# A change to a kernel

A Trainium2 kernel in Tile. Each change is traced through the code before it is run; then its result is given, and at the end why.

## The inputs

From the reference program:

~~~python
D_MODEL = 1024
BATCH = 1
SEQ = 2048
DEPTH = 1
POOL_WINDOWS = (2, 4, 8, 16)
POOL_GROUPS = len(POOL_WINDOWS)
POOL_GROUP_DIM = D_MODEL // 8
POOL_WIDTH = POOL_GROUPS * POOL_GROUP_DIM
HGRN_HEAD_DIM = 128
HGRN_HEADS = D_MODEL // HGRN_HEAD_DIM
HGRN_WIDTH = HGRN_HEADS * HGRN_HEAD_DIM
CHUNK = 64
NORM_EPS = 1e-6
IN_SIZES = (POOL_WIDTH, POOL_WIDTH, HGRN_WIDTH, HGRN_WIDTH, HGRN_WIDTH, HGRN_WIDTH, D_MODEL, D_MODEL)
IN_WIDTH = sum(IN_SIZES)
kernel_name = "hybrid_pool_hgrn2_gated_block"
_drawn_inputs = setup_inputs
def setup_inputs(seed: int = 0) -> dict:
    key = jax.random.key(seed)
    ks = jax.random.split(key, 16)
    L, D = DEPTH, D_MODEL
    nrm = jax.random.normal
    return {
        "x": nrm(ks[0], (BATCH, SEQ, D), jnp.float32),
        "c": nrm(ks[1], (BATCH, D), jnp.float32),
        "w_ada": nrm(ks[2], (L, D, 3 * D), jnp.float32) * (0.5 * D ** -0.5),
        "b_ada": nrm(ks[3], (L, 3 * D), jnp.float32) * 0.02,
        "g_pre": 1.0 + 0.02 * nrm(ks[4], (L, D), jnp.float32),
        "g_post": 1.0 + 0.02 * nrm(ks[5], (L, D), jnp.float32),
        "w_in": nrm(ks[6], (L, D, IN_WIDTH), jnp.float32) * D ** -0.5,
        "pool_w": nrm(ks[7], (L, POOL_GROUPS, POOL_GROUP_DIM, POOL_GROUP_DIM), jnp.float32) * POOL_GROUP_DIM ** -0.5,
        "pool_scale": 1.0 + 0.02 * nrm(ks[8], (L, POOL_WIDTH), jnp.float32),
        "lb_logits": nrm(ks[9], (L, HGRN_WIDTH), jnp.float32),
        "hgrn_norm_g": 1.0 + 0.02 * nrm(ks[10], (L, HGRN_HEAD_DIM), jnp.float32),
        "w_pool_o": nrm(ks[11], (L, POOL_WIDTH, D), jnp.float32) * POOL_WIDTH ** -0.5,
        "w_hgrn_o": nrm(ks[12], (L, HGRN_WIDTH, D), jnp.float32) * HGRN_WIDTH ** -0.5,
        "w_out": nrm(ks[13], (L, D, D), jnp.float32) * D ** -0.5,
    }
def setup_inputs(seed=0):
    import zlib
    import numpy as np
    out = dict(_drawn_inputs(seed))
    spreads = {}
    factors = {'g_pre': 6.838, 'g_post': 22.411, 'pool_scale': 26.62, 'hgrn_norm_g': 64.0}
    for name, (base, spread) in spreads.items():
        noise = np.random.default_rng([zlib.crc32(name.encode()), seed]).standard_normal(out[name].shape)
        drawn = base * np.exp(spread * noise) if base else spread * noise
        out[name] = __import__('jax').numpy.asarray(drawn.astype(out[name].dtype))
    for name, factor in factors.items():
        out[name] = (out[name] * factor).astype(out[name].dtype)
    return out
~~~

## The kernel

This version passes the check below. Parts that the changes do not touch are left out, as marked.

~~~python
from contextlib import ExitStack, nullcontext
import numpy as np
import concourse.bass as bass
import concourse.tile as tile
from concourse import mybir
from concourse._compat import with_exitstack
F32 = mybir.dt.float32
F32R = mybir.dt.float32r
BF16 = mybir.dt.bfloat16
U8 = mybir.dt.uint8
I32 = mybir.dt.int32
AF = mybir.ActivationFunctionType
ALU = mybir.AluOpType
AX = mybir.AxisListType
MUL, ADD, SUB, MAX, MIN = ALU.mult, ALU.add, ALU.subtract, ALU.max, ALU.min
P = 128
SEQ = 2048
D = 1024
T = 512
NT = T // P
NB = T // 32
NPASS = SEQ // 1024
KT = D // P
NH = 8
NG = 4
WINDOWS = (2, 4, 8, 16)
HALO = 16
EPS = 1e-6
O_PV, O_PG, O_Q, O_F, O_I, O_G, O_MP, O_MH = 0, 512, 1024, 2048, 3072, 4096, 5120, 6144
LOOK = 4
MASK_W = P + 2 * 64 + 5 * NT * 64
NU = 76
GAP = 5
FAST_V, FAST_Y = True, True
ORDER_IN = ("x0", "x1", "h0", "h1", "x2", "h2", "h3", "x3", "h4", "h5", "h6", "h7")
KINDS = (("m", "gp"), ("gp", "m"))
def _constants():
    s = np.arange(P)[:, None]
    t = np.arange(P)[None, :]
    def odd(h):
        return np.array([i for i in range(P) if (i // h) % 2 == 1])
    cols = []
    def add(full, idx, reps=NT):
        m = full[:, idx] if idx is not None else full
        cols.append(np.tile(m, (1, reps)))
# ... lines 46 to 60 left out
def tile_block(ctx: ExitStack, tc: tile.TileContext, x, c, w_ada, b_ada, g_pre, g_post, w_in,
# ... lines 62 to 64 left out
    V, A, G, PE, SP = nc.vector, nc.scalar, nc.gpsimd, nc.tensor, nc.sync
# ... lines 66 to 68 left out
    cst = ctx.enter_context(tc.tile_pool(name="cst", bufs=1))
    wrp = ctx.enter_context(tc.tile_pool(name="wrp", bufs=7))
    wp = ctx.enter_context(tc.tile_pool(name="wp", bufs=LOOK))
    up = ctx.enter_context(tc.tile_pool(name="up", bufs=NU))
    vp = ctx.enter_context(tc.tile_pool(name="vp", bufs=2))
    qp = ctx.enter_context(tc.tile_pool(name="qp", bufs=5))
    sp = ctx.enter_context(tc.tile_pool(name="sp", bufs=4))
    dp = ctx.enter_context(tc.tile_pool(name="dp", bufs=1, space=bass.MemoryType.DRAM))
    pj = ctx.enter_context(tc.tile_pool(name="pj", bufs=4, space=bass.MemoryType.PSUM))
    ph = ctx.enter_context(tc.tile_pool(name="ph", bufs=1, space=bass.MemoryType.PSUM))
    px = ctx.enter_context(tc.tile_pool(name="px", bufs=2, space=bass.MemoryType.PSUM))
    def utile(name, dt=F32):
        return up.tile([P, T], dt, tag="u", name=name)
    def dram(name, shape):
        return dp.tile(shape, F32, name=name, tag=name)
    def after(ins):
        return tc.issue_after(ins.ins) if ins is not None else nullcontext()
# ... lines 86 to 90 left out
    def store(key, dst, src):
        last["st"] = SP.dma_start(dst, src)
    def gated(dst, src, key=None):
        with after(last["st"]):
            return SP.dma_start(dst, src)
    def later(dst, src):
        with after(last["whl"]):
            return gated(dst, src)
    ident = cst.tile([P, P], F32, name="ident")
# ... lines 100 to 110 left out
    mask = cst.tile([P, MASK_W], U8, name="mask")
    icnt = cst.tile([P, NG * HALO], F32, name="icnt")
    def const_setup():
        for o in range(0, MASK_W, T):
            w = min(T, MASK_W - o)
            mi = utile(f"mask_i{o}", I32)
            SP.dma_start(mi[:, 0:w], mask_d[:, o:o + w])
            G.tensor_copy(mask[:, o:o + w], mi[:, 0:w])
        SP.dma_start(icnt, icnt_d)
    pst = px.tile([P, T], F32, tag="px", name="pst")
    PE.transpose(pst[:, 0:48], rows, ident[0:48, 0:48])
    vec = cst.tile([P, 48], F32, name="vec")
    V.tensor_copy(vec, pst[:, 0:48])
    def col(nm, i=None):
        a, b = idx[nm]
        return vec[:, a:b] if i is None else vec[:, a + i:a + i + 1]
    small = cst.tile([P, 64], F32, name="small")
# ... lines 128 to 139 left out
    mh = cst.tile([P, 8], F32, name="mh")
# ... lines 141 to 145 left out
    def split(src32, hi, lo, e=None):
        return A.copy(hi, src32), (e or V).tensor_tensor(lo, src32, hi.bitcast(F32), op=SUB)
    def raw_load(name, srcs):
        raw = wrp.tile([P, T], F32, tag="wr", name=f"wr{name}")
        SP.dma_start(raw if srcs[1] is None else raw.rearrange("p (k n) -> p k n", n=srcs[1]), srcs[0])
        return raw
    def item_tile(name):
        return wp.tile([P, 2 * T], F32R, tag="whl", name=f"whl{name}")
    def item_split(name, raw):
        w = item_tile(name)
        split(raw, w[:, 0:T], w[:, T:2 * T])
        return w
    def keep(key, w, again):
        if again:
            scr[key] = dram("scr_" + "_".join(map(str, key)), [P, 2 * T])
            store(key, scr[key], w.bitcast(F32))
    def again(key, name):
        w = item_tile(name)
        last["whl"] = SP.dma_start(w.bitcast(F32), scr[key])
        return w
    def plain_item(key, src):
        def make():
            name = f"{len(ready)}"
            return [item_split(name, early.pop(key) if key in early else raw_load(name, (src, None)))]
        items.append((1, make, None))
    def quad_items(key, oa, ob, keep_it):
        def make():
# ... lines 173 to 176 left out
            def ld(nm, o, half):
                r[nm] = raw_load(f"{base}{nm}", (w_quad[o // P, half], None))
            def one(i, nm):
                w = item_split(f"{base + i}", r[nm])
                keep((key, i), w, keep_it)
                return w
            def f0():
                if key in made:
                    r["11"], r["12"] = made.pop(key)
                else:
                    ld("11", oa, 0)
                ld("21", ob, 0)
                ld("22", ob, 1)
                if "12" not in r:
                    ld("12", oa, 1)
                return one(0, "11")
            def f1():
                r["s1"] = wrp.tile([P, T], F32, tag="wr", name=f"wr{base}s1")
                V.tensor_tensor(r["s1"], r["21"], r["22"], op=ADD)
                return one(1, "s1")
            def f2():
                V.tensor_tensor(r["21"], r["11"], r["21"], op=SUB)
                V.tensor_tensor(r["11"], r["s1"], r["11"], op=SUB)
                return one(2, "11")
            def f3():
                w = one(3, "12")
                V.tensor_tensor(r["12"], r["12"], r["11"], op=SUB)
                return w
# ... lines 205 to 207 left out
    def flush_due():
        while due:
            store("due", *due.pop(0))
    def factor_step(steps):
        flush_due()
        once(steps)
# ... lines 214 to 217 left out
            def ld(i=i, r=r):
                for nm, k, z in (("11", 0, 0), ("21", 0, 1), ("12", 1, 0), ("22", 1, 1)):
                    r[nm] = utile(f"ra{key}{i}{nm}")
                    SP.dma_start(r[nm], src[(2 * i + k) * P:(2 * i + k + 1) * P, z * T:(z + 1) * T])
            def put(f, nm, i=i, r=r):
                if f in whole:
                    scr[key, f, i] = dram(f"scr_{key}_{f}_{i}", [P, T])
                    due.append((scr[key, f, i], r[nm]))
                    return
                w = [utile(f"rf{key}{f}{i}{z}", F32R) for z in range(2)]
                split(r[nm], w[0], w[1])
                scr[key, f, i] = dram(f"scr_{key}_{f}_{i}", [P, 2 * T])
                for z in range(2):
                    due.append((scr[key, f, i][:, z * T:(z + 1) * T], w[z].bitcast(F32)))
            def sub(o, a, b, r=r):
                tt(r[o], r[a], r[b], op=SUB)
            def sums(r=r, i=i):
                r["s1"] = utile(f"rs{key}{i}")
                tt(r["s1"], r["21"], r["22"], op=ADD)
# ... lines 237 to 266 left out
    def more():
        return pending or state["prep"] < len(items)
    def take(look=LOOK):
        i = state["use"]
        if outs and i - outs[0][0] > 3:
            store("out", *outs.pop(0)[1:])
        state["use"] = i + 1
        while len(ready) < i + look and more():
            prep()
        w = ready[i]
        ready[i] = None
        return w if isinstance(w, tuple) else (w[:, 0:T], w[:, T:2 * T])
    line = {"on": False, "it": None}
    def mm(o, l, r, start, stop):
        with after(line["it"] if line["on"] else None):
            line["it"] = PE.matmul(o, lhsT=l, rhs=r, start=start, stop=stop, skip_group_check=True)
        return line["it"]
    def turn(o, i):
        with after(line["it"] if line["on"] else None):
            line["it"] = PE.transpose(o, i, ident)
    def three(ps, w, rhs, start, stop):
        hi, lo = w
        n = len(rhs)
        for k in range(n):
            wh, wl = hi[:, k * P:(k + 1) * P], lo[:, k * P:(k + 1) * P]
            rh, rl = rhs[k]
            mm(ps, wh, rh, start and k == 0, False)
            mm(ps, wh, rl, False, False)
            mm(ps, wl, rh, False, stop and k == n - 1)
    def bank(name):
        return pj.tile([P, T], F32, tag="pj", name=name)
    psa = [ph.tile([P, T], F32, tag=f"ph{i}", name=f"psa{i}") for i in range(2)]
    def side(name, i):
        if i < 2:
            return ph.tile([P, T], F32, tag=f"ph{i}", name=name)
        return px.tile([P, T], F32, tag="px", name=name)
    shv = cst.tile([P, 8], F32, name="shv")
    scv = cst.tile([P, 8], F32, name="scv")
    def ada_load(q):
        parts = []
        for kk in range(KT):
            wa = utile(f"wa{q}_{kk}")
            SP.dma_start(wa.rearrange("p (w n) -> p w n", w=2),
                         w_ada[kk * P:(kk + 1) * P, 0:2 * D].rearrange("p (w n) -> p w n", w=2)
                         [:, :, q * 256:(q + 1) * 256])
            parts.append(wa)
        return parts
    cz = cst.tile([P, KT, 32], F32, name="cz")
# ... lines 315 to 317 left out
    def ada_mul(q):
        for kk in range(KT):
            o = psa[1][32 * (kk % 4):32 * (kk % 4) + 32, :]
            it = PE.matmul(o, lhsT=cz[:, kk, :], rhs=parts[q][kk], start=kk < 4, stop=kk >= 4, skip_group_check=True)
        sums[q] = utile(f"ar{q}")
        behind["ar"] = A.copy(sums[q], psa[1])
        return it
    def ada_done(q):
        r = sums.pop(q)
        for j in range(4):
            it = PE.transpose(psa[0][:, j * P:(j + 1) * P], r[:, j * P:(j + 1) * P], ident)
        v = small[:, 56:60]
        V.tensor_reduce(v, psa[0].rearrange("p (j a b) -> p j a b", j=4, b=32)[:, :, :, 0], axis=AX.X, op=ADD)
        sl = slice(q * 2, q * 2 + 2)
        V.tensor_tensor(shv[:, sl], v[:, 0:2], col("bsh")[:, sl], op=ADD)
        V.tensor_tensor(scv[:, sl], v[:, 2:4], col("bsc")[:, sl], op=ADD)
        iv = V.scalar_tensor_tensor(scv[:, sl], scv[:, sl], 1.0, col("gpre")[:, sl], op0=ADD, op1=MUL)
        return it, iv
    pwt = cst.tile([P, NG * P], F32, name="pwt")
    def poolw_setup():
        SP.dma_start(pwt.rearrange("p (g d) -> p g d", d=P), pool_w.rearrange("g c d -> c g d"))
    def pv_load(g):
        wt = [utile(f"pvt{g}_{z}") for z in range(2)]
        for z in range(2):
            SP.dma_start(wt[z], w_pv_t[g * P:(g + 1) * P, z * T:(z + 1) * T])
        return wt
    def pv_merge(g, wt):
        out = []
        for half in range(2):
            ps = px.tile([P, T], F32, tag="px", name=f"pvm{g}_{half}")
            for i in range(4):
                k = 2 * i + half
                mm(ps[:, i * P:(i + 1) * P], wt[k // 4][:, (k % 4) * P:(k % 4 + 1) * P],
                   pwt[:, g * P:(g + 1) * P], True, True)
            raw = wrp.tile([P, T], F32, tag="wr", name=f"wrpv{g}_{half}")
            A.copy(raw, ps)
            out.append(raw)
        made["gp", 2 * g] = out
    ggd = dram("ggd", [2, P, T])
    gsum, gpart = {}, {}
    def gate_steps():
        def ld(n, q):
            gpart[n, q] = []
            for kk in (2 * q, 2 * q + 1):
                wa = utile(f"wg{n}_{kk}")
                later(wa, w_ada[kk * P:(kk + 1) * P, 2 * D + n * T:2 * D + (n + 1) * T])
                gpart[n, q].append((kk, wa))
        def add(n, q):
            for kk, wa in gpart.pop((n, q)):
                V.scalar_tensor_tensor(gsum[n], wa, cact[:, kk:kk + 1], gsum[n], op0=MUL, op1=ADD)
        return ([lambda z=z: ld(z // 4, z % 4) for z in range(8)], [lambda z=z: add(z // 4, z % 4) for z in range(8)])
    def gate_bias(n):
        gsum[n] = utile(f"gacc{n}")
        G.memset(gsum[n], 0.0)
        gated(gsum[n][0:1, :], b_ada[0:1, 2 * D + n * T:2 * D + (n + 1) * T])
    def gate_rows(n):
        gp = utile(f"gp{n}")
        gated(gp, g_post[0:1, n * T:(n + 1) * T].broadcast_to([P, T]))
        return gp
    def gate_sum(n):
        pg = bank(f"pgate{n}")
        g = gsum[n]
        mm(pg, one128, g, True, True)
        A.copy(g, pg)
    def gate_out(n, gp):
        V.tensor_tensor(gp, gp, gsum.pop(n), op=MUL)
        store("gg", ggd[n], gp)
    S = [cst.tile([P, P], F32, name=f"S{h}") for h in range(NH)]
    for h in range(NH):
        G.memset(S[h], 0.0)
    PT = [cst.tile([P, NT, P], F32, name=f"PT{i}") for i in range(2)]
    for i in range(2):
        G.memset(PT[i], 0.0)
    halo = cst.tile([P, NG, HALO], F32, name="halo")
    G.memset(halo, 0.0)
    rst = cst.tile([P, SEQ // P], F32, name="rst")
    def v2(ap, n):
        return ap.rearrange("p (a b) -> p a b", b=n)
    def bc(ap, n):
        return ap.unsqueeze(2).broadcast_to([P, ap.shape[1], n])
    def tt(o, a, b, op=MUL, e=None):
        return (e or V).tensor_tensor(o, a, b, op=op)
    def xsq(tok, xs):
        s2 = sp.tile([P, 2], F32, tag="xss", name=f"xss{tok}")
        for n in range(2):
            jx = sp.tile([P, T], BF16, tag="jx", name=f"jx{tok}_{n}", bufs=1)
            A.activation(jx, xs[n], AF.Square, scale=1.0 / 32, accum_out=s2[:, n:n + 1])
        r = rst[:, tok:tok + 1]
        G.tensor_scalar(r, s2[:, 0:1], s2[:, 1:2], EPS, op0=ADD, op1=ADD)
        tt(r, r, mh[:, 0:1], op=ALU.pow, e=G)
        return r
    def x_rows(tok, load):
        xs = [utile(f"x{tok}_{n}") for n in range(2)]
        for n in range(2):
            load(xs[n], x[tok * P:(tok + 1) * P, n * T:(n + 1) * T])
        return xs
    def x_first(cx, xss):
# ... lines 415 to 420 left out
        pts += [px.tile([P, T], F32, tag="px", name=f"xT{k}") for k in (4, 5)] + [psa[0]]
# ... lines 422 to 429 left out
    def x_turn(xss, k, tk, pt_):
        PE.transpose(pt_[:, tk * P:(tk + 1) * P], xss[tk][k // 4][:, (k % 4) * P:(k % 4 + 1) * P], ident)
    def x_turned(cx, k, pt_, on_act):
        h32 = cx["h32"][0, k] = utile(f"h32_0_0_{k}")
        return A.copy(h32, pt_) if on_act else V.tensor_copy(h32, pt_)
    def x_last(cx, xss):
        pt_ = px.tile([P, T], F32, tag="px", name="xT7")
        for tk in range(NT):
            x_turn(xss, KT - 1, tk, pt_)
        x_turned(cx, KT - 1, pt_, False)
    one128 = cst.tile([P, P], F32, name="one128")
    G.memset(one128, 1.0)
    def r_row(p, t, cx):
        pr = px.tile([P, T], F32, tag="px", name=f"pr{p}_{t}") if p == 0 else bank(f"pr{p}_{t}")
        dg = utile(f"dg{p}_{t}")
        for tk in range(NT):
            tok = p * 8 + t * NT + tk
            sl = slice(tk * P, (tk + 1) * P)
            V.tensor_scalar(dg[:, sl], ident, rst[:, tok:tok + 1], None, op0=MUL)
            mm(pr[:, sl], one128, dg[:, sl], tk == 0, True)
        r = utile(f"rr{p}_{t}")
        A.copy(r, pr)
        cx["rr"][t] = r
    def xt_load(p, t, k, cx, load):
        xt = utile(f"h32_{p}_{t}_{k}")
        load(xt, x_t[k * P:(k + 1) * P, (2 * p + t) * T:(2 * p + t + 1) * T])
        cx["h32"][t, k] = xt
    def x_stats(tok):
        xsq(tok, x_rows(tok, gated))
    def x_cols(p, t, i, cx):
        cs = []
        for half in range(2):
            xc = utile(f"xc{p}_{t}_{i}_{half}")
            v = xc.rearrange("p (a n) -> p a n", n=256)
            tok = p * 8 + t * NT + half * 2
            gated(v, x[tok * P:(tok + 2) * P, i * 256:(i + 1) * 256].rearrange("(a p) n -> p a n", p=P))
            for a in range(2):
                V.tensor_scalar(v[:, a, :], v[:, a, :], rst[:, tok + a:tok + a + 1], None, op0=MUL)
            cs.append(v)
        cx["xc"][t, i] = cs
    def h_scale(t, k, cx):
        src = cx["h32"][t, k]
        tt(src, src, cx["rr"][t])
        A.activation(src, src, AF.Identity, bias=shv[:, k:k + 1], scale=scv[:, k:k + 1])
    def h_in(p, t, k, cx):
# ... lines 475 to 478 left out
        else:
            src = px.tile([P, T], F32, tag="px", name=f"xT{p}_{t}_{k}")
# ... lines 481 to 488 left out
    def part(p, nm, i, src, cx):
        hi, lo = utile(f"h{nm}{p}_{i}", F32R), utile(f"l{nm}{p}_{i}", F32R)
        cx["mv"][nm, i] = (hi, lo)
        return split(src, hi, lo)
# ... lines 493 to 503 left out
    def quad(name, cx, got, tick):
        mv = cx["mv"]
        def prod(ps, nm, start):
            three(ps, take(), [mv[nm, i] for i in range(4)], start, True)
        def snap(ps, nm):
            o = utile(f"{nm}{name}")
            A.copy(o, ps)
            return o
        a, b = bank("pa" + name), bank("pb" + name)
        prod(a, "B11", True)
        A.copy(b, a)
        e = bank("pe" + name)
        prod(e, "T1", True)
        s5 = snap(e, "c22")
        tick()
        prod(a, "T2", False)
        u2 = snap(a, "c12")
        tick()
        prod(b, "B21", False)
        got(0, 0, b)
        tick()
        prod(a, "T3", False)
        tt(s5, a, s5, op=ADD)
        got(1, 1, s5)
        tick()
        prod(e, "B22", False)
        tt(u2, e, u2, op=ADD)
        got(0, 1, u2)
        tick()
        prod(a, "T4", False)
        got(1, 0, a)
        tick()
    gens = [0]
    def f_got(p, h, t, u, cx):
        F = utile(f"F{p}_{h}_{t}") if t == 0 else u
        A.activation(F, u, AF.Sigmoid)
        cx["F"][h, t] = F
    def q_got(p, h, t, u, cx):
        sg = utile(f"sq{p}_{h}_{t}")
        A.activation(sg, u, AF.Sigmoid)
        tt(sg, u, sg)
        cx["Q"][h, t] = sg
    def hgrn(p, h, t, cx):
        n = f"{p}_{h}_{t}"
        F, Q = cx["F"].pop((h, t)), cx["Q"].pop((h, t))
        A.activation(F, F, AF.Identity, bias=lb[:, h:h + 1], scale=oml[:, h:h + 1])
        V.tensor_scalar(F, F, 1e-30, None, op0=MAX)
        QR = qp.tile([P, NB, 48], F32, tag="qr", name="QR" + n)
        A.copy(QR[:, :, 0:32], Q.rearrange("p (c t) -> p c t", t=32))
        K = utile("K" + n)
        A.activation(K, F, AF.Identity, bias=1.0, scale=-1.0)
        tt(Q, Q, F)
        yield
        TT = utile("TT" + n)
        Tb = {1: F}
        o = 0
        for hh in (1, 2, 4, 8, 16, 32, 64):
            w = T // (2 * hh)
            a = v2(Tb[hh], 2)
            Tb[2 * hh] = TT[:, o:o + w]
            o += w
            tt(Tb[2 * hh], a[:, :, 0], a[:, :, 1])
        yield
        pt = PT[gens[0] % 2]
        s48 = psa[gens[0] % 2].rearrange("p (c w) -> p c w", c=NT)
        gens[0] += 1
        vh = cx["V"][h]
        def te(hh, i):
            return v2(Tb[hh], 2)[:, :, i]
        def vv(cc):
            return vh[:, t * NT + cc, :]
        def kup(hh):
            a = v2(K, 2 * hh)[:, :, 0:hh]
            tt(a, a, bc(te(hh, 1), hh))
        def qup(hh):
            a = v2(Q, 2 * hh)[:, :, hh:2 * hh]
            tt(a, a, bc(te(hh, 0), hh))
        moff = [0]
        def put(dst, src):
            w = src.shape[2]
            if len(dst.shape) == 3:
                m = mask[:, moff[0]:moff[0] + 4 * w].rearrange("p (a b) -> p a b", b=w)
                moff[0] += 4 * w
                shp = [P, NT, 4, w]
                V.copy_predicated(dst.rearrange("p (c a) b -> p c a b", c=NT), m.unsqueeze(1).broadcast_to(shp),
                                  src.unsqueeze(2).broadcast_to(shp))
                return
            a, b = dst.shape[2:]
            m = mask[:, moff[0]:moff[0] + NB * w].rearrange("p (c q a b) -> p c q a b", c=NT, q=4, b=b)
            moff[0] += NB * w
            V.copy_predicated(dst.rearrange("p (c q) a b -> p c q a b", c=NT), m,
                              src.rearrange("p c (a b) -> p c a b", b=b).unsqueeze(2)
                              .broadcast_to([P, NT, 4, a, b]))
        def blk(ap, b, hh):
            r = ap.rearrange("p (b a w) -> p b a w", b=b, w=2 * hh)[:, :, :, hh:2 * hh]
            return r[:, :, 0, :] if T // b == 2 * hh else r
        def sub(X, i, w, hh):
            r = X[:, :, i * w:(i + 1) * w]
            return r if hh == w else r.rearrange("p b (a w) -> p b a w", w=hh)
        def bcb(ap, b, hh):
            r = ap.rearrange("p (b a) -> p b a", b=b)
            if r.shape[2] == 1:
                return r.broadcast_to([P, b, hh])
            return r.unsqueeze(3).broadcast_to([P, b, r.shape[2], hh])
        ptf = pt.rearrange("p c t -> p (c t)")
        def scores(X):
            for i in range(NB):
                r0 = (i % 4) * 32
                mm(s48[r0:r0 + 32, i // 4, 0:48], K[:, i * 32:(i + 1) * 32], X[:, i, :], True, True)
        def build(hh, b, w):
            X = qp.tile([P, b, 3 * w], F32, tag="qr", name=f"X{hh}_{n}")
            A.copy(sub(X, 0, w, hh), blk(Q, b, hh))
            qup(hh)
            qo = blk(Q, b, 2 * hh)
            A.copy(sub(X, 1, w, 2 * hh), qo)
            tq = Tb[hh].rearrange("p (a b) -> p a b", b=4)
            xr = sub(X, 2, w, 2 * hh)
            tt(xr, qo, bcb(tq[:, :, 1], b, 2 * hh))
            tt(qo, xr, bcb(tq[:, :, 0], b, 2 * hh))
            return X
        A.copy(sub(QR, 2, 16, 1), blk(Q, NB, 1))
        qup(1)
        yield
        yield
        scores(QR)
        put(ptf.rearrange("p (b w) -> p b w", w=32), s48[:, :, 0:32])
        put(blk(ptf, NB, 1), s48[:, :, 32:48])
        kup(1)
        X = build(2, NB, 16)
        for _ in range(GAP - 1):
            yield
        for hh in (2, 8):
            scores(X)
            put(blk(ptf, NB, hh), s48[:, :, 0:16])
            put(blk(ptf, NB, 2 * hh), s48[:, :, 16:32])
            put(blk(ptf, NB, 2 * hh), s48[:, :, 32:48])
            kup(hh)
            kup(2 * hh)
            if hh == 2:
                X = build(8, NB, 16)
            else:
                X = qp.tile([P, T], F32, tag="qr", name=f"X32_{n}")
                x32 = X[:, 0:T // 2].rearrange("p (b w) -> p b w", w=32)
                A.copy(x32, blk(Q, NB // 2, 32))
                qup(32)
                x64 = X[:, T // 2:T].rearrange("p (b w) -> p b w", w=64)
                tq = Tb[32].rearrange("p (a b) -> p a b", b=4)
                q64 = blk(Q, NT, 64)
                tt(x64, q64, bc(tq[:, :, 1], 64))
            for _ in range(GAP):
                yield
        s64 = s48
        for cc in range(NT):
            o = cc * P
            mm(s64[0:32, cc, 0:32], K[:, o:o + 32], x32[:, 2 * cc, :], True, True)
            mm(s64[32:64, cc, 32:96], K[:, o + 32:o + 64], Q[:, o + 64:o + P], True, True)
            mm(s64[64:96, cc, 0:32], K[:, o + 64:o + 96], x32[:, 2 * cc + 1, :], True, True)
            mm(s64[0:32, cc, 32:96], K[:, o:o + 32], x64[:, cc, :], True, True)
        A.copy(pt[0:64, :, 64:128], s64[0:64, :, 32:96])
        A.copy(pt[0:32, :, 32:64], s64[0:32, :, 0:32])
        A.copy(pt[64:96, :, 96:128], s64[64:96, :, 0:32])
        kup(32)
        kup(64)
        tt(q64, x64, bc(tq[:, :, 0], 64))
        yield
        yield
        pk = px.tile([P, T], F32, tag="px", name="pk" + n)
        for cc in range(NT):
            turn(pk[:, cc * P:(cc + 1) * P], K[:, cc * P:(cc + 1) * P])
        KS = utile("KS" + n)
        A.copy(KS, pk)
        yield
        yield
        pd = px.tile([P, NT, P], F32, tag="px", name="pd" + n)
        for cc in range(NT):
            mm(pd[:, cc, :], KS[:, cc * P:(cc + 1) * P], vv(cc), True, True)
        SC = utile("SC" + n)
        sts = [S[h]]
        for cc in range(NT):
            nxt = SC[:, cc * P:(cc + 1) * P]
            V.scalar_tensor_tensor(nxt, sts[-1], Tb[128][:, cc:cc + 1], pd[:, cc, :], op0=MUL, op1=ADD)
            sts.append(nxt)
        yield
        yield
        yield
        po = px.tile([P, NT, P], F32, tag="px", name="po" + n)
        for cc in range(NT):
            mm(po[:, cc, :], pt[:, cc, :], vv(cc), True, False)
            mm(po[:, cc, :], Q[:, cc * P:(cc + 1) * P], sts[cc], False, True)
        A.copy(S[h], sts[NT])
        ss = sp.tile([P, NT], F32, tag="ss", name="ss" + n)
        for cc in range(NT):
            junk = sp.tile([P, T], BF16, tag="jx", name=f"junk{cc}_{n}", bufs=1)
            A.activation(junk[:, 0:P], po[:, cc, :], AF.Square, accum_out=ss[:, cc:cc + 1])
        G.tensor_scalar(ss, ss, 1.0 / P, EPS, op0=MUL, op1=ADD)
        tt(ss, ss, mh[:, 0:NT], op=ALU.pow, e=G)
        yield
        yield
        on = utile("on" + n)
        for cc in range(NT):
            A.activation(on[:, cc * P:(cc + 1) * P], po[:, cc, :], AF.Copy, scale=ss[:, cc:cc + 1])
        yield
        yield
        pot = px.tile([P, T], F32, tag="px", name="pot" + n)
        for cc in range(NT):
            turn(pot[:, cc * P:(cc + 1) * P], on[:, cc * P:(cc + 1) * P])
        og = cx["G"].pop((h, t))
        V.scalar_tensor_tensor(og, pot, col("ng"), og, op0=MUL, op1=MUL)
        two_out("G", p, h, t, og, cx, h == NH - 1)
        yield
    def pv_got(p, g, t, u, cx):
        n = f"{p}_{g}_{t}"
        w = WINDOWS[g]
        PV = qp.tile([P, HALO + T], F32, tag="qr", name="PV" + n)
        A.copy(PV[:, 0:HALO], halo[:, g, :])
        A.copy(PV[:, HALO:], u)
        A.copy(halo[:, g, :], PV[:, T:T + HALO])
        cur, lo = PV, 0
        sh = 1
        while sh < w:
            nx = qp.tile([P, HALO + T], F32, tag="qr", name=f"W{sh}_{n}")
            lo += sh
            tt(nx[:, lo:], cur[:, lo:], cur[:, lo - sh:HALO + T - sh], op=ADD)
            cur = nx
            sh *= 2
        pm = utile("pm" + n)
        V.scalar_tensor_tensor(pm, cur[:, HALO:], 1.0 / w, PV[:, HALO:], op0=MUL, op1=SUB)
        if p == 0 and t == 0:
            e0 = pm[:, 0:HALO]
            tt(e0, cur[:, HALO:2 * HALO], icnt[:, g * HALO:(g + 1) * HALO])
            tt(e0, e0, PV[:, HALO:2 * HALO], op=SUB)
        cx["pw"][g, t] = pm
    def pg_got(p, g, t, u, cx):
        n = f"{p}_{g}_{t}"
        sg = utile("spg" + n)
        A.activation(sg, u, AF.Sigmoid)
        tt(sg, u, sg)
        V.scalar_tensor_tensor(sg, cx["pw"].pop((g, t)), col("psc", g), sg, op0=MUL, op1=MUL)
        two_out("P", p, g, t, sg, cx, g == NG - 1)
    def g_got(p, h, t, u, cx):
        sg = utile(f"sgg{p}_{h}_{t}")
        A.activation(sg, u, AF.Sigmoid)
        tt(sg, u, sg)
        cx["G"][h, t] = sg
    def m_got(p, j, row, t, u, cx):
        s = utile(f"sgm{p}_{j}_{row}") if t == 0 else u
        A.activation(s, u, AF.Sigmoid)
        last["st"] = A.dma_start(cx["Sd"][j, row][:, t, :], s)
    def v_job(p, t, grp, q, cx, hook=None):
        if q == 0:
            cx["psV"] = [bank(f"psV{p}_{t}_{grp}_{tk}") for tk in range(NT)]
        pss = cx["psV"]
        it = None
        first = p == 0 and t == 0 and grp == 0
        def mul(k, w, tk, short=False):
            hh, hl = cx["mv"][("B11", "B21", "B12", "B22")[2 * t + k % 2], k // 2]
            xh, xl = hh[:, tk * P:(tk + 1) * P], hl[:, tk * P:(tk + 1) * P]
            mm(pss[tk], xh, w[0], k == 0, False)
            im = mm(pss[tk], xh, w[1], False, False)
            return im if short else mm(pss[tk], xl, w[0], False, k == KT - 1)
        if q < 3:
            for k2 in range(2):
                w = take(2 if first else LOOK)
                with after(it):
                    for tk in range(NT):
                        im = mul(2 * q + k2, w, tk, first and q + k2 == 0)
                    if first and q + k2 == 0:
                        for tk in range(NT):
                            im = mm(pss[tk], cx["mv"]["B11", 0][1][:, tk * P:(tk + 1) * P], w[0], False, False)
                if hook is not None:
                    it = hook(2 * q + k2, im)
            return
        ws = [take(), take(LOOK - 1)]
        for tk in range(NT):
            for k2 in range(2):
                mul(2 * q + k2, ws[k2], tk)
            vt = utile(f"V{p}_{t}_{grp}_{tk}")
            A.copy(vt, pss[tk])
            store("Vd", cx["Vd"][:, t * NT + tk, grp * T:(grp + 1) * T], vt)
    def v_head(p, h, cx):
        vt = vp.tile([P, 8, P], F32, tag="v", name=f"V{p}_{h}")
        gated(vt, cx["Vd"][:, :, h * P:(h + 1) * P], "Vd")
        cx["V"][h] = vt
    def rows7(name, mv, got, step, whole=(), swap=False):
        sd = [side(f"rx{name}B{tk}", tk) for tk in range(NT)]
        acc, s, w_ = [], [], []
        def done(nm, tk, ps):
            if nm == "B11":
                acc.append(bank(f"ra{name}{tk}"))
                A.copy(acc[tk], ps)
            elif nm == "B21":
                got(0, 0, tk, ps)
            elif nm == "T1":
                s.append(utile(f"rs{name}{tk}"))
                A.copy(s[tk], ps)
            elif nm == "T2":
                w_.append(utile(f"rw{name}{tk}"))
                A.copy(w_[tk], ps)
            elif nm == "T3":
                tt(s[tk], ps, s[tk], op=ADD)
                got(1, 1, tk, s[tk])
            elif nm == "B22":
                tt(w_[tk], ps, w_[tk], op=ADD)
                got(0, 1, tk, w_[tk])
            else:
                got(1, 0, tk, ps)
        for nm in ("B11", "B21", "T1", "T2", "T3", "B22", "T4"):
            ps = acc
            if nm == "T1":
                sd = [side(f"rx{name}T{tk}", tk) for tk in range(NT)]
            if nm in ("B11", "B21", "T1", "B22"):
                ps = sd
            def mul(i, w, tk):
                first = i == 0 and nm in ("B11", "T1")
                if swap:
                    wh, wl = (z[:, tk * P:(tk + 1) * P] for z in w)
                    xh, xl = mv[nm, i]
                    mm(ps[tk], wh, xh, first, False)
                    mm(ps[tk], wh, xl, False, False)
                    return mm(ps[tk], wl, xh, False, i == 3)
                xh, xl = (z[:, tk * P:(tk + 1) * P] for z in mv[nm, i])
                mm(ps[tk], xh, w[0], first, False)
                mm(ps[tk], xh, w[1], False, False)
                return mm(ps[tk], xl, w[0], False, i == 3)
            if nm in whole:
                ws = [take(whole[nm] - i) for i in range(4)]
                for tk in range(NT):
                    with after(it):
                        for i in range(4):
                            it = mul(i, ws[i], tk)
                    done(nm, tk, ps[tk])
                continue
            for i in range(2):
                w = take()
                for tk in range(NT):
                    mul(i, w, tk)
                step(nm, i)
            ws = [take(LOOK + 2 * (nm == "T3" and bool(whole))), take(LOOK - 1 + 2 * (nm == "T3" and bool(whole)))]
            for tk in range(NT):
                for i in (2, 3):
                    it = mul(i, ws[i - 2], tk)
                done(nm, tk, ps[tk])
            step(nm, 2)
    def two_out(nm, p, i, t, src, cx, stay):
        if stay and nm == "G":
            cx["g32"][t, i] = src
        elif stay:
            hi, lo = utile(f"{nm}h{p}_{i}_{t}", F32R), utile(f"{nm}l{p}_{i}_{t}", F32R)
            split(src, hi, lo)
            cx["g" + nm][i, t] = (hi, lo)
        else:
            store((nm, i), cx[nm + "d"][i][:, t, :], src)
    def two_in(nm, p, i, cx):
        for t in range(2):
            if nm == "G":
                raw = cx["g32"][t, i] = utile(f"{nm}{p}_{i}_{t}")
                gated(raw, cx["Gd"][i][:, t, :], (nm, i))
                continue
            hi, lo = utile(f"{nm}h{p}_{i}_{t}", F32R), utile(f"{nm}l{p}_{i}_{t}", F32R)
            raw = lo.bitcast(F32)
            gated(raw, cx[nm + "d"][i][:, t, :], (nm, i))
            cx["g" + nm][i, t] = (hi, lo)
    def two_split(nm, i, cx):
        for t in range(2):
            hi, lo = cx["g" + nm][i, t]
            split(lo.bitcast(F32), hi, lo)
    def sig_in(p, j, w, cx):
        nj, nw = (j + 1, w) if j + 1 < KT else (0, w + 1)
        if (j, w) == (0, 0):
            cx["sm"][j, w] = sig_load(p, j, w, cx)
        if nw < 1:
            cx["sm"][nj, nw] = sig_load(p, nj, nw, cx)
        return cx["sm"].pop((j, w))
    def sig_load(p, j, w, cx):
        r = []
        for t in range(2):
            s = utile(f"sm{p}_{j}_{w}_{t}")
            gated(s, cx["Sd"][j, w][:, t, :], ("Sd", j, w))
            r.append(s)
        return r
    def a_job(p, j, cx):
        w = take()
        sm = sig_in(p, j, 0, cx)
        for t in range(2):
            ps = bank(f"psA{p}_{j}_{t}")
            three(ps, w, [cx["gP"][g, t] for g in range(NG)], True, True)
            tt(sm[t], ps, sm[t])
            cx["a"][j, t] = sm[t]
            tick()
    def forms(name, i, src):
        z4 = ((0, 2 * i), (0, 2 * i + 1), (1, 2 * i), (1, 2 * i + 1))
        b11, b21, b12, b22 = (src.pop(z) for z in z4)
        t1, t2 = utile(f"{name}t1_{i}"), utile(f"{name}t2_{i}")
        tt(t1, b12, b11, op=SUB)
        tt(b12, b22, b12, op=SUB)
        tt(t2, b22, t1, op=SUB)
        tt(b21, b21, t2, op=SUB)
        src.update({("T1", i): t1, ("T2", i): t2, ("T3", i): b12, ("B22", i): b22, ("T4", i): b21})
    NEXT = {"B11": "T1", "B21": "T2", "T1": "T3", "T2": "B22", "T3": "T4"}
    def next_parts(p, nm, i, tag, src, cx):
        if nm in NEXT:
            for k in ((0,), (1,), (2, 3))[i]:
                cx["ip"] = part(p, NEXT[nm] + tag, k, src.pop((NEXT[nm], k)), cx)
    class Tagged(dict):
        def __init__(self, src, tag):
            self.src, self.tag = src, tag
        def __getitem__(self, k):
            return self.src[k[0] + self.tag, k[1]]
    def g_half(p, h, cx):
        part(p, ("B11", "B21")[h % 2] + "g", h // 2, cx["g32"][0, h], cx)
    def b_fast(p, cx, first, more_steps):
        sm, after_all = {}, []
        def sig7(n, t, i):
            for jj in ((0,), (1,), (2, 3))[i]:
                s = sm[n, t, jj] = utile(f"sm{p}_{4 * n + jj}_1_{t}")
                later(s, cx["Sd"][4 * n + jj, 1][:, t, :])
# ... lines 920 to 930 left out
        def step(nm, i):
            if nm == "B11":
                once(first)
            next_parts(p, nm, i, "g", cx["g32"], cx)
            if nm in ("B11", "T1", "T3", "B22"):
                sig7(*{"B11": (0, 0), "T1": (1, 1), "T3": (0, 1), "B22": (1, 0)}[nm], i)
            if (nm, i) in (("B22", 2), ("T4", 0)):
                once(after_all)
            more_steps(nm, i)
        rows7(f"B{p}", Tagged(cx["mv"], "g"), got, step, swap=True)
        return after_all
    def gg_in(p, cx):
        cx["gg"] = []
        for n in range(2):
            g = utile(f"gg{p}_{n}")
            gated(g, ggd[n], "gg")
            cx["gg"].append(g)
    def y_fast(p, cx, last_forms, more_steps):
        fin = p == NPASS - 1
        rs = [[sp.tile([P, 2], F32, tag="ys7", name=f"ys7_{p}_{t}_{tk}", bufs=8) for tk in range(NT)] for t in range(2)]
        ys, xr = {}, {}
        def x_in(t, tk):
            tok = p * 8 + t * NT + tk
            for n in range(2):
                xr[t, tk, n] = utile(f"xr{p}_{t}_{tk}_{n}")
                later(xr[t, tk, n], x[tok * P:(tok + 1) * P, n * T:(n + 1) * T])
        behind = []
        def got(n, t, tk, src):
            if fin and (n, t) == (0, 1):
                x_in(0, tk)
            jy = sp.tile([P, T], BF16, tag="jx", name=f"jy{p}_{t}_{n}_{tk}", bufs=1)
# ... lines 962 to 1028 left out
    def krow(src, k, o):
        return src[k * P:(k + 1) * P, o:o + T]
    held = {}
    def hold_last():
        n = 0
        for f in (5, 6):
            for i in (2, 3):
                w = []
                for z in range(2):
                    if n < 7:
                        w.append(wrp.tile([P, T], F32R, tag="wr", name=f"wl{f}{i}{z}"))
                    else:
                        w.append(utile(f"wl{f}{i}{z}", F32R))
                    SP.dma_start(w[z].bitcast(F32), scr["y7", f, i][:, z * T:(z + 1) * T])
                    n += 1
                held["y7", f, i] = tuple(w)
    def whole_item(src):
        r = []
        n = len(items)
        items.append((1, lambda: [item_split(f"{len(ready)}", r.pop())], lambda: r.append(raw_load(f"i{n}", (src(), None)))))
    FORMED = {"v7": (w_in[:, O_I:O_I + D], (0, 1, 6), (2, 3, 4, 5)), "y7": (w_out, (0, 1), ()), "b7": (w_hgrn_o, (0, 1, 6), ())}
    def factor_items(key, fin=True):
        src, plain, whole = FORMED[key]
        for f in range(7):
            for i in range(4):
                z = (key, f, i)
                if key == "y7" and fin and f > 4 and i > 1:
                    items.append((1, lambda z=z: [held.pop(z)], None))
                elif f in plain:
                    k, c = {0: (0, 0), 1: (1, 0), 6: (1, 1)}[f]
                    whole_item(lambda i=i, k=k, c=c: krow(src, 2 * i + k, c * T))
                elif f in whole:
                    whole_item(lambda z=z: scr[z])
                else:
                    items.append((1, lambda z=z: [again(z, f"{len(ready)}")], None))
    for p in range(NPASS):
        if p > 0 and FAST_V:
            factor_items("v7")
        for t in range(0 if p > 0 and FAST_V else 2):
            for grp in range(2):
                for k in range(KT):
                    plain_item(("v", grp, k), krow(w_in, k, O_I + grp * T))
        for h in range(NH):
            quad_items(("fq", h), O_F + h * P, O_Q + h * P, p == 0)
            for kind in KINDS[h == NH - 1]:
                if kind == "m":
                    quad_items(("m", h), O_MP + h * P, O_MH + h * P, p == 0)
                else:
                    quad_items(("gp", h), (O_PV if h % 2 == 0 else O_PG) + (h // 2) * P, O_G + h * P, p == 0)
        for j in range(KT):
            if p == 0:
                plain_item(("a", j), w_po[j])
            else:
                whole_item(lambda j=j: w_po[j])
        factor_items("b7")
        factor_items("y7", p == NPASS - 1)
    active = []
    def tick():
        for g in list(active):
            try:
                next(g)
            except StopIteration:
                active.remove(g)
    def once(steps):
        if steps:
            steps.pop(0)()
    parts = {}
    xss = [x_rows(tk, SP.dma_start) for tk in range(NT)]
    for q in range(4):
        parts[q] = ada_load(q)
        for k in (2 * q, 2 * q + 1)[:7 - 2 * q]:
            early["v", 0, k] = raw_load(f"e{k}", (krow(w_in, k, O_I), None))
    xs1 = [x_rows(NT + tk, SP.dma_start) for tk in range(NT)]
    behind = {}
    ix, ic = x_first(cxs[0], xss)
    it = ada_mul(0)
    with after(ix), after(ic):
        prep()
    with after(it), after(ix):
        it, iv = ada_done(0)
    def h_first(cx, iv):
        h0 = [cx["h32"][0, k] for k in range(2)]
        for k, nm in enumerate(("B11", "B21")):
            hi, lo = utile(f"h{nm}0_0", F32R), utile(f"l{nm}0_0", F32R)
            with after(iv):
                ia = A.activation(hi, h0[k], AF.Identity, bias=shv[:, k:k + 1], scale=scv[:, k:k + 1])
                h32 = cx["h32"][0, k] = utile(f"h32f_{k}")
                iv = V.tensor_scalar(h32, h0[k], scv[:, k:k + 1], shv[:, k:k + 1], op0=MUL, op1=ADD)
            cx["mv"][nm, 0] = (hi, lo)
        for k, nm in enumerate(("B11", "B21")):
            hi, lo = cx["mv"][nm, 0]
            with after(iv):
                iv = tt(lo, cx["h32"][0, k], hi.bitcast(F32), op=SUB)
                if k == 0:
                    prep()
        return ia, iv
    ia, iv = h_first(cxs[0], iv)
    with after(iv), after(it):
        x_last(cxs[0], xss)
    behind["pe"] = it
    def h_pair(q):
        with after(behind["pe"]):
            it, iv = ada_done(q)
        for k in (2 * q, 2 * q + 1):
            with after(iv), after(it):
                ia, iv = h_in(0, 0, k, cxs[0])
        behind.update(pe=it, a=ia, v=iv)
        return it
    def mul_next(q):
        with after(behind["pe"]):
            behind["pe"] = ada_mul(q)
        return behind["pe"]
    def at_start(k, it):
        behind["pe"] = it
        if k in (1, 2, 4):
            it = h_pair((k + 2) // 2)
        if k in (0, 1, 3):
            it = mul_next((0, 1, 3).index(k) + 1)
        return it
    for p in range(NPASS):
        cx = cxs[p]
        mixes = [lambda p=p, i=i, cx=cx: h_mix(p, i, cx) for i in range(4)]
        if p == 0:
            behind.update(a=ia, v=iv)
            for q in range(4):
                if q == 2:
                    early["v", 0, KT - 1] = raw_load("e7", (krow(w_in, KT - 1, O_I), None))
                    for k in range(KT):
                        xt_load(0, 1, k, cx, SP.dma_start)
                with after(behind["v"]), after(behind["a"]), after(behind["ar"]):
                    v_job(p, 0, 0, q, cx, at_start)
            with after(behind["v"]), after(behind["a"]):
                for tk in range(NT):
                    xsq(NT + tk, xs1[tk])
                r_row(0, 1, cx)
            const_setup()
            poolw_setup()
            late = [lambda k=k: h_in(0, 1, k, cxs[0]) for k in range(KT)]
        if p > 0 and FAST_V:
            def v_got(n, t, tk, src):
                vt = src
                if t == 0:
                    vt = utile(f"V{p}_{t}_{n}_{tk}")
                    A.copy(vt, src)
                store("Vd", cx["Vd"][:, t * NT + tk, n * T:(n + 1) * T], vt)
            def v_step(nm, i):
                if nm == "B11":
                    for k in ((0,), (1,), (2, 3))[i]:
                        forms("x", k, cx["h32"])
                next_parts(p, nm, i, "", cx["h32"], cx)
                once(loads)
                if nm == "T1":
                    for _ in ((0,), (1,), (2, 3))[i]:
                        once(left)
            rows7(f"V{p}", cx["mv"], v_got, v_step)
        vj = [] if p > 0 and FAST_V else [(t, grp, q) for t in range(2) for grp in range(2) for q in range(4)]
        if p == 0:
            vj = vj[4:]
        for n, (t, grp, q) in enumerate(vj):
            if (t, grp, q) == (1, 0, 0):
                while late:
                    once(late)
            v_job(p, t, grp, q, cx)
            if t == 0:
                for _ in range(3):
                    once(late)
            elif q != 2:
                once(mixes)
        while mixes and p == 0:
            once(mixes)
        psa[:] = [ph.tile([P, T], F32, tag=f"ph{i}", name=f"psa{p}_{i}") for i in range(2)]
        behind_heads = []
        for key in (("b7", "y7", "v7"), ())[p]:
            behind_heads += row_factors(key, *FORMED[key])
        every = [0]
        def htick():
            tick()
            every[0] += 1
            if every[0] % 11 in (1, 3, 5, 7, 9):
                factor_step(behind_heads)
        line.update(on=p > 0, it=None)
        for h in range(NH):
            if 0 < h < NH - 1:
                v_head(p, h + 1, cx)
            n = f"{p}_{h}"
            def fq(row, t, u):
                (f_got, q_got)[row](p, h, t, u, cx)
            def gp(row, t, u):
                if row == 1:
                    g_got(p, h, t, u, cx)
                elif h % 2 == 1:
                    pg_got(p, h // 2, t, u, cx)
                else:
                    pv_got(p, h // 2, t, u, cx)
            wt = pv_load(h // 2) if p == 0 and h % 2 == 0 else None
            steps = []
            def tick_in():
                htick()
                once(steps)
            quad("fq" + n, cx, fq, htick)
            if h == 0:
                for z in range(2):
                    v_head(p, z, cx)
            active.extend(hgrn(p, h, t, cx) for t in range(2))
            if wt:
                pv_merge(h // 2, wt)
            htick()
            for i, kind in enumerate(KINDS[h == NH - 1]):
                if kind == "gp":
                    quad("gp" + n, cx, gp, htick)
                else:
                    if h == NH - 1:
                        steps += [lambda: None]
                        steps += [lambda g=g: two_in("P", p, g, cx) for g in range(NG - 1)]
                        steps += [lambda g=g: two_split("P", g, cx) for g in range(NG - 1)]
                    quad("m" + n, cx, lambda row, t, u: m_got(p, h, row, t, u, cx), tick_in)
                htick()
            while steps:
                once(steps)
            if p + 1 < NPASS:
                x_stats(8 + h)
        line["on"] = False
        for j in range(KT):
            if j > 0:
                two_in("G", p, j - 1, cx)
            if j > 1:
                g_half(p, j - 2, cx)
                if j % 2 == 1:
                    forms("g", j // 2 - 1, cx["g32"])
            a_job(p, j, cx)
            factor_step(behind_heads)
        while behind_heads or due:
            factor_step(behind_heads)
        g_half(p, NH - 2, cx)
        while active:
            tick()
        g_half(p, NH - 1, cx)
        g_loads, g_adds = gate_steps() if p == 0 else ([], [])
        rows_r = [lambda t=t: r_row(1, t, cxs[1]) for t in range(2)] if p == 0 else []
        def b_step(nm, i):
            if nm == "B11" and i < 2:
                once(rows_r)
            if p == 0 and (nm, i) == ("B11", 0):
                for n in range(2):
                    gate_bias(n)
            if nm in ("B11", "B21", "T1"):
                once(g_loads)
            if nm in ("T1", "T2"):
                for _ in range(1 + i % 2):
                    with after(cx["ib"]):
                        once(g_adds)
            if p == 0 and (nm, i) == ("T4", 0):
                rows_g.extend(gate_rows(n) for n in range(2))
        rows_g = []
        last_forms = b_fast(p, cx, [lambda: forms("g", 3, cx["g32"])], b_step)
        if p > 0:
            gg_in(p, cx)
        late = []
        if p + 1 < NPASS:
            nx = cxs[p + 1]
            def x_half(k):
                part(1, ("B11", "B21")[k % 2], k // 2, nx["h32"][0, k], nx)
            def load4(n):
                for k in range(4 * n, 4 * n + 4):
                    xt_load(1, 0, k, nx, gated)
            def gate_late(n):
                with after(cx["iy"]):
                    gate_out(n, rows_g[n])
            def one(k):
                if k < KT:
                    with after(cx["iy"]):
                        h_scale(0, k, nx)
                if k > 0:
                    x_half(k - 1)
            cx["gg"] = rows_g
            early = {("B11", 0): [lambda: load4(0), lambda: gate_sum(0), lambda: gate_sum(1)],
                     ("B11", 1): [lambda: load4(1)],
                     ("B11", 2): [lambda: gate_out(0, rows_g[0])],
                     ("T1", 1): [lambda: gate_late(1)]}
            for k, z in enumerate((("T1", 1), ("T1", 2), ("T2", 0), ("T2", 0), ("T2", 1), ("T2", 1), ("T2", 2), ("T2", 2), ("T3", 0))):
                early.setdefault(z, []).append(lambda k=k: one(k))
            def y_step(nm, i):
                for g in early.pop((nm, i), ()):
                    g()
                if nm in ("T1", "T2"):
                    for k in ((0,), (1,), (2, 3))[i]:
                        xt_load(1, 1, k + 4 * (nm == "T2"), nx, later)
                if nm in ("B22", "T4") and (nm, i) not in (("T4", 1), ("T4", 2), ("B22", 0)):
                    for k in ((0, 1, 2), (3, 4, 5), (6, 7))[i - 1 if nm == "B22" else 2]:
                        with after(cx["iy"]):
                            h_scale(1, k, nx)
            y_fast(p, cx, last_forms, y_step)
            assert not early
        else:
            y_fast(p, cx, last_forms, lambda nm, i: None)
    assert all(w is None for w in ready) and not more()
_INS = ["x", "c", "w_ada", "b_ada", "g_pre", "g_post", "w_in", "pool_w", "pool_scale", "lb_logits",
        "hgrn_norm_g", "w_pool_o", "w_hgrn_o", "w_out"]
def kernel(**inputs):
    import concourse.bacc as _bacc
    from concourse.bass_utils import run_bass_kernel_spmd as _run
    nc = _bacc.Bacc("TRN2", target_bir_lowering=False, num_devices=1, dynamic_dma_scratch_size=1024)
    arrays, args = {}, []
    feed = {k: np.ascontiguousarray(inputs[k]) for k in _INS}
    feed.update(_constants())
    feed["w_pv_t"] = np.ascontiguousarray(feed["w_in"][0, :, O_PV:O_PV + NG * P].T)
    feed["x_t"] = np.ascontiguousarray(feed["x"][0].T)
    feed["w_quad"] = np.ascontiguousarray(
        feed["w_in"][0].reshape(4, 2, P, -1, P).transpose(3, 1, 2, 0, 4)).reshape(-1, 2, P, T)
    feed["w_po"] = np.ascontiguousarray(feed["w_pool_o"][0].reshape(4, P, KT, P).transpose(2, 1, 0, 3)).reshape(KT, P, T)
    for name, a in feed.items():
        arrays[f"in_{name}_dram"] = a
        args.append(nc.dram_tensor(f"in_{name}_dram", a.shape, mybir.dt.from_np(a.dtype), kind="ExternalInput").ap())
    args.append(nc.dram_tensor("out_0_dram", (1, SEQ, D), F32, kind="ExternalOutput").ap())
    with tile.TileContext(nc) as tc:
        tile_block(tc, *args)
    r = _run(nc, [arrays], core_ids=[0])
    return r.results[0]["out_0_dram"]
~~~

## The check

Each version is built for the chip and then run in the instruction-level simulator with its race detector on. The run must end, and the outputs must be finite and agree with the reference within bounds. A version can fail by a data race, a semaphore race, a deadlock, NaN or inf, wrong values, a read of memory that it has not written, or a refusal by the build. The simulator fills memory that was never written with NaN and refuses most reads of bytes that still belong to an earlier tile. Tile gives a tile its slot at its first write; tiles of one tag take their slots in the order in which the code first writes them, while other ready work may be reordered; a deadlock over slots is found when the kernel is built. The race detector takes semaphore waits and drains, with what follows from them, as order. Queue order serves between TensorE's matmuls and transposes, except in the row-tile case below; on another engine it does not order a compute instruction's write after an earlier compute instruction's read, whatever the distance. It also counts as data races, when nothing orders them, two engines on one PSUM bank and 32-partition quadrant, reads included; two matmuls from different row tiles of one tiling mode into one bank and quadrant; and two Pool instructions in which different Q7 cores both read or both write the same 16 partitions, the cores being counted from each operand's start partition. A wait on an engine's compute instruction covers its earlier compute instructions. Most reads of SBUF or PSUM bytes last written under another tensor's name are refused, padding included.

## Change 1, to the kernel above

~~~diff
--- before.py
+++ after.py
@@ -1206,7 +1206,7 @@
             every[0] += 1
             if every[0] % 11 in (1, 3, 5, 7, 9):
                 factor_step(behind_heads)
-        line.update(on=p > 0, it=None)
+        line.update(on=True, it=None)
         for h in range(NH):
             if 0 < h < NH - 1:
                 v_head(p, h + 1, cx)
~~~

### Trace

1. One hunk. `line.update(on=p > 0, it=None)` becomes `on=True`. It touches no buffer, shape, semaphore or index by itself. It alters pass 0's head loop only: `mm` and `turn` there now run under `after(line["it"])`, so TensorE is issued in code order from `quad("fq0_0")` until `line["on"] = False`. The pools TensorE depends on are "pj" (4), "px" (2), "ph", "whl" (4), "wr" (7) and "u" (76).

2. Can the edges form a cycle by themselves? Each edge points from an instruction to an earlier one in code. Data edges do too, so only slots can close a cycle. The Trainium skill's PSUM page says matmul writes land in issue order, and no access or semaphore is added. Races and values are not where the change bites.

3. Does `pv_merge`, which pass 1 lacks, stick under the fixed order? It writes two "px" tiles and frees them by `A.copy(raw, ps)`, which needs "wr" slots. After the last fq `take()`, three m items are prepared: raws 11, 21, 22, 12 and s1, five tiles. Two more make 7, which fits. This closes, subject to the unprinted part of `prep`.

4. "px" in the generators. Next calls run: pk at #21, pd at #23, po at #26, on at #28, pot at #30, for both t. `pv_merge` falls between #21 and #22, after pk is copied out. No third tile lands between po and its readers. Closed.

5. "pj": a, b, e of one quad plus the next a. All readers precede the next b in code. But `prod(a, "T3", False)` writes a bank that `u2 = snap(a, "c12")` must first read, and `snap` needs a new "u" slot. So T3 waits on a "u" slot; this link matters below.

6. Permanent "u" tiles during the heads: `quad` reads `mv[nm, i]` for B11, T1, T2, B21, T3, B22, T4, four i each, hi and lo: 7*4*2 = 56. That leaves 20.

7. Tick numbering. After `active.extend`: one `htick` (#1), m (#2-#7), `htick` (#8), gp (#9-#14), `htick` (#15), next fq (#16-#21), `htick` (#22, the new head's #1), then m's T1 tick (#23, new #2), T2 (#24), B21 (#25), T3 (#26).

8. Take head 1, at its m quad's `u2` after T2. Head 0 past #23: K, KS and TT are dead, Q and SC remain: 4. Head 1 past #2: F, Q, K, TT for two t: 8. Head 0's `sgg` tiles wait for pot at #30: 2. Head 0's `pm`, kept in `cx["pw"]` until head 1's gp: 2. `s5`: 1. That is 17, and `u2` makes 18, so 74 of 76.

9. What does pass 0 add that pass 1 does not? `row_factors`, run from `htick`. Its `ld` allocates four `ra` tiles at once, `sums` a fifth, and `put` a pair of `rf` tiles held until `flush_due`. With key order b7, y7, v7, b7 splits come first (its whole set is empty). More than two such tiles live at that point exceed the 20. The exact step order is partly left out, but steps fall on five of every eleven ticks, heads take 21 ticks, and a group of four stays live over several steps, so odd heads meet this.

10. When `u2` (or a tile just before it) finds no slot, who can free one? Head 0's Q and SC die at po, #26. Head 1's F dies at `kup(1)`, after `scores(QR)`, in new #5, also #26. `sgg` dies at pot, `pm` at head 1's gp. The b7 raws 11, 21 and 12 die after later `put` splits, which need "u" tiles that come later in the tag's order. Pending stores can free `rf` pairs, not the four raws.

11. Is po reachable? Unchained, TensorE can take po and the scores ahead of T3, since they need no new "u" tile. That breaks the jam in the passing version. Chained, po and the scores come after `prod(a, "T3", False)` in the line; T3 waits for `u2`; `u2` waits for a slot that po or the scores would free. The cycle closes.

12. Pass 1 with the line on: 74 tiles there, no factor tiles. It fits, which agrees with the unmodified pass 1 running.

13. Weighing: the expected fault is a slot deadlock in pass 0's heads, found at the build, before any run. The residual doubt is the unprinted step order of `row_factors`, which might keep fewer than three tiles live at those points. No other fault was found. Forecast: deadlock.

Verdict before the run: it deadlocks (chance of passing: 24 in 100).

### Result

The version deadlocked.

~~~text
DeadlockException: Deadlock detected!
Tile V0_2_2080 (needed by I-2081, InstDMACopy from kernel.py::95) is waiting for a slot of tag 'v' of pool 'vp' (bufs=2); all of that tag's slots are held by V0_0_1510, V0_1_1512.
Tile rfb7310_2393 (needed by I-2395, InstTensorCopy from kernel.py::147) is waiting for a slot of tag 'u' of pool 'up' (bufs=76); all of that tag's slots are held by F0_1_0_2161, K0_1_0_2306, K0_1_1_2313, SC0_0_0_2362, SC0_0_1_2372, TT0_1_0_2377, TT0_1_1_2385, c12fq0_1_2140, c22m0_1_2355, hB110_0_423, hB110_1_495, hB110_2_538, hB110_3_614, hB210_0_428, hB210_1_500, hB210_2_543, hB210_3_619, hB220_0_789, hB220_1_835, hB220_2_847, hB220_3_893, hT10_0_990, hT10_1_1045, hT10_2_1141, hT10_3_1205, hT20_0_986, hT20_1_1041, hT20_2_1137, hT20_3_1201, hT30_0_994, hT30_1_1049, hT30_2_1145, hT30_3_1209, h [cut]
Tile whl68_2571 (needed by I-2572, InstTensorCopy from kernel.py::147) is waiting for a slot of tag 'whl' of pool 'wp' (bufs=4); all of that tag's slots are held by whl64_2338, whl65_2398, whl66_2421, whl67_2457.
Tile X8_0_1_1_2733 (needed by I-2734, InstTensorCopy from kernel.py::615) is waiting for a slot of tag 'qr' of pool 'qp' (bufs=5); all of that tag's slots are held by QR0_1_0_2304, QR0_1_1_2311, X2_0_1_0_2538, X2_0_1_1_2563, X8_0_1_0_2706.
Tile wr7422_2794 (needed by I-2795, InstDMACopy from kernel.py::150) is waiting for a slot of tag 'wr' of pool 'wrp' (bufs=7); all of that tag's slots are held by wr6711_2449, wr6712_2455, wr6721_2451, wr6722_2453, wr67s1_2569, wr7411_2790, wr7421_2792.
If the tiles on a line above must be live at the same time, raise bufs= for their tag or give some of them another tag.
  line 1343, in kernel: with tile.TileContext(nc) as tc:
~~~

## Trying a fix

Steps 9 to 11 found it: rfb7310_2393 finds all 76 "u" slots taken beside SC0_0_0_2362 and c22m0_1_2355; that list is cut. The repair must keep factor tiles out of the chained heads; the existing a_job loop and drain can run every step before b_fast needs them.

~~~diff
--- before.py
+++ after.py
@@ -1201,10 +1201,6 @@
         for key in (("b7", "y7", "v7"), ())[p]:
             behind_heads += row_factors(key, *FORMED[key])
-        every = [0]
         def htick():
             tick()
-            every[0] += 1
-            if every[0] % 11 in (1, 3, 5, 7, 9):
-                factor_step(behind_heads)
         line.update(on=True, it=None)
         for h in range(NH):
~~~

The chained heads then peak near 74 of 76 "u" tiles, as in pass 1; the pvt pair and the pm pair never coincide. The a_job loop holds about 63, and likely 9 factor tiles make 72, with the line off. Items that read scr follow b7's first eight plain items, so the drain still comes first. The doubts are the left-out step order and a second deadlock over "wr" or "px" around pv_merge. A pass is more likely than not. Chance of passing: 72 in 100.

The patched version passed the check.

The run confirms that the build and the check pass once no factor step runs in the heads; the patched version was not run on a chip. The patch cures the fault and keeps the chained line. It gives up the interleaving of `factor_step` with the heads. "The repair must keep factor tiles out" is too strong: `po` issued ahead of T3 could also break the cycle. The count of "likely 9 factor tiles" rests on left-out lines, and the run does not prove it.

## Why change 1 failed

The deciding rule comes from the message (slots) and the code (`after`, `snap`): `prod(a, "T3", False)` may not overwrite `a` before `u2` is copied, and under the chain the matmuls that would release a slot for `u2` stand behind T3. The tile that the message names, rfb7310_2393, comes before this `u2` in the order of the tag, so `u2` waits behind it for the same slots. Before the change the line was off in pass 0, so `po` could overtake T3 and free its tiles.

On a chip. The build stops while the instructions are being ordered, so no program exists and nothing reaches a chip.

The trace in hindsight. Step 1's list of the pools TensorE depends on is incomplete: `scores` reads "qr" tiles and `vv` reads "v" tiles, and the message shows both tags full; the forecast did not rest on that list. Steps 10 and 11 decided it, and recounted they hold.

Step 9 rested on the left-out step order of `row_factors` and guessed that more than two factor tiles are live at that point. The message supports it: the waiting tile is a b7 split, and 73 counted tiles leave three slots. The patched version, with no factor tile in the heads, agrees. Step 10's "or a tile just before it" is what happened. The seven "wr" holders printed do not test step 3's count, since head 1 runs no `pv_merge`; the patched version, which runs it under the chain in pass 0, built. The doubt left in step 13 is settled.

To carry over. When a change fixes the issue order of an engine that could run ahead, count the live tiles of each shared tag at every write, and check that the instruction which frees a slot is not placed behind one that waits for that slot, directly or through other instructions.
